# A change to a kernel

A Trainium2 kernel in raw Bass. Each change is traced through the code before it is run; then its result is given, and at the end why.

## The inputs

From the reference program:

~~~python
D_MODEL = 1024
BATCH = 1
SEQ = 256
DEPTH = 2
N_HEADS_MLA = 8
MLA_QK_NOPE = 64
MLA_QK_ROPE = 32
MLA_V = 64
MLA_Q_RANK = 768
MLA_KV_RANK = 256
MLA_QK = MLA_QK_NOPE + MLA_QK_ROPE
N_HEADS_SB = 8
SB_HEAD = 64
N_HEADS_MOBA = 8
MOBA_HEAD = 64
MOBA_BLOCK = 256
MOBA_TOPK = 3
MOBA_Q_CHUNK = 32
Q_BLOCK = 128
ROPE_THETA = 500000.0
PARTIAL_ROPE_DIM = MOBA_HEAD // 4
D_FF = 4 * D_MODEL
N_BRANCH = 3
EPS = 1e-6
NEG_INF = -1e30
W_MLA = N_HEADS_MLA * MLA_V
W_SB = N_HEADS_SB * SB_HEAD
W_MOBA = N_HEADS_MOBA * MOBA_HEAD
IN_SPLITS = (MLA_Q_RANK, MLA_KV_RANK, MLA_QK_ROPE, 3 * W_SB, 3 * W_MOBA, N_BRANCH * D_MODEL)
D_IN = sum(IN_SPLITS)
SPLIT_POINTS = [int(v) for v in np.cumsum(IN_SPLITS)[:-1]]
N_A_LAYERS = DEPTH // 2
N_B_LAYERS = DEPTH - N_A_LAYERS
N_DENSE = (DEPTH + 1) // 2
N_MOE = DEPTH // 2
ROPE_THETA_2 = 10000.0
LN_EPS = 1e-5
DN_ALPHA = (2.0 * DEPTH) ** 0.25
DN_BETA = (8.0 * DEPTH) ** -0.25
RET_HEADS = 4
RET_DK = D_MODEL // RET_HEADS
NSA_HEADS = 16
def setup_inputs(seed=0):
    out = dict(first_inputs(seed))
    for name, value in second_inputs(seed + 1).items():
        if name != "x":
            out[name + "_2"] = value
    return out
def setup_inputs(seed=0):
    import zlib
    import numpy as np
    out = dict(_drawn_inputs(seed))
    spreads = {}
    factors = {'norm1_g': 3.93,
     'q_norm_g': 8.0,
     'kv_norm_g': 8.0,
     'ret_gn_g_2': 17.796,
     'cmp_k_pe_2': 8.0,
     'cmp_k_w1_2': 2.858,
     'cmp_v_pe_2': 3.748}
    for name, (base, spread) in spreads.items():
        noise = np.random.default_rng([zlib.crc32(name.encode()), seed]).standard_normal(out[name].shape)
        drawn = base * np.exp(spread * noise) if base else spread * noise
        out[name] = __import__('jax').numpy.asarray(drawn.astype(out[name].dtype))
    for name, factor in factors.items():
        out[name] = (out[name] * factor).astype(out[name].dtype)
    return out
~~~

## The kernel

This version passes the check below. Parts that the changes do not touch are left out, as marked.

~~~python
from contextlib import ExitStack
import numpy as np
import concourse.bass as bass
from concourse import mybir
F32 = mybir.dt.float32
F32R = mybir.dt.float32r
BF16 = mybir.dt.bfloat16
I32 = mybir.dt.int32
ALU = mybir.AluOpType
ACT = mybir.ActivationFunctionType
AX = mybir.AxisListType.X
P = 128
S = 256
NT = S // P
# ... lines 15 to 19 left out
UROWS = 2
UCOLS = 512
USIZE = UROWS * UCOLS
KB = D // P
HD = 64
NH = 8
# ... lines 26 to 36 left out
NSA_H, NSA_G = 16, 4
CMP_LEN, CMP_STRIDE, N_CMP, CMP_HID = 32, 16, 15, 256
# ... lines 39 to 47 left out
    chunks, after, own = [(0, "b", i * 512, i * 512) for i in range(4)], [-2] * FIRST_MODS, [True] * FIRST_MODS
# ... lines 49 to 61 left out
MOD_CHUNKS, MOD_AFTER, MOD_OWN = modulation_schedule()
RAW_MODS = [m for m, own in enumerate(MOD_OWN) if not own]
# ... lines 64 to 70 stand in the diff
def mods_after(unit):
    return [m for m, after in enumerate(MOD_AFTER) if after == unit]
# ... lines 73 to 79 stand in the diff
                ("minus_from", P), ("minus", P), ("earlier", P), ("causal", 2 * P), ("iota", P),
                ("cmp_mask", 2 * N_CMP), ("cmp_valid", 2 * N_CMP), ("ret_cos", 2 * P), ("ret_sin", 2 * P),
# ... lines 82 to 86 left out
NCONST = _n
NFIRST = CONST_AT["minus_from"][0]
def shape_constants():
# ... lines 90 to 114 left out
    const = np.concatenate([np.asarray(parts[n], f) for n, _ in CONST_WIDTHS], axis=1)
# ... lines 116 to 123 left out
    def at(self, name, more=0):
        v = self.n.get(name, 0) + more
        for reg, stride in self.loops:
            if stride.get(name):
                v = reg * stride[name] + v
        return v
    def add(self, name, k=1):
        self.n[name] = self.n.get(name, 0) + k
# ... lines 132 to 153 left out
        unit = self.n["unit"] - 1
# ... lines 155 to 169 left out
    before, loops = dict(c.n), c.loops
# ... lines 171 to 183 left out
def program(nc, a, consts, decays, out):
    ctx = ExitStack()
    with ctx:
        def sb(name, shape, dt=F32):
            return ctx.enter_context(nc.sbuf_tensor(name, shape, dt))
        def sem(name):
            return ctx.enter_context(nc.semaphore(name))
# ... lines 191 to 193 left out
        const = sb("const", [P, NCONST])
# ... lines 195 to 201 left out
        mod_a = sb("mod_a", [P, 3 * D])
# ... lines 203 to 205 left out
        att = sb("att", [P, 6144])
# ... lines 207 to 216 left out
        ps = ctx.enter_context(nc.psum_tensor("ps", [P, 8, 512], F32))
        with ExitStack() as attentions:
            proj = attentions.enter_context(nc.sbuf_tensor("proj", [P, NT, 2560], F32))
            qT = attentions.enter_context(nc.sbuf_tensor("qT", [P, NH, S], F32))
            kT = attentions.enter_context(nc.sbuf_tensor("kT", [P, NH, S], F32))
# ... lines 222 to 230 left out
        def k_(name):
            return const[:, CONST_AT[name][0]:CONST_AT[name][1]]
# ... lines 233 to 244 left out
        job_ready = sem("job_ready")
        job_act = sem("job_act")
        job_dve = sem("job_dve")
        src_ready = sem("src_ready")
        vec_ready = sem("vec_ready")
        act_ready = sem("act_ready")
# ... lines 251 to 283 left out
        gates = mod_b[:, 0:2 * D].rearrange("p (t n) -> p t n", t=NT)
# ... lines 285 to 306 left out
        CW = NSA_G * N_CMP
# ... lines 308 to 311 left out
        cmp_hid = [att[0:CW, at:at + CMP_HID] for at in (2048, 0)]
        cmp_hidT = att[:, 2304:2304 + 2 * CW].rearrange("p (b n) -> p b n", b=2)
        cmp_hid_heads = att[:, 2560:2560 + 2 * NSA_H * N_CMP].rearrange("p (b n) -> p b n", b=2)
        cmp_w2 = mod_a[:, 0:256].rearrange("p (w b n) -> p w b n", w=2, b=2)
# ... lines 316 to 326 stand in the diff
        own_p = [att[:, i * 1024:(i + 1) * 1024] for i in range(2)]
        own_pT = [att[:, 3072 + i * 1024:3072 + (i + 1) * 1024] for i in range(2)]
# ... lines 329 to 344 left out
        def pe_program(pe, c):
            def clear(e):
                e.wait_ge(t_lo, c.at("t", 2))
                e.wait_ge(job_act, c.at("job_a", 1))
                e.wait_ge(job_dve, c.at("job_d", 1))
# ... lines 350 to 355 left out
            def unit(e, lhs, tiles, k0, banks, width, first, last, blocks=UROWS, at=0):
# ... lines 357 to 365 left out
                for t in range(tiles):
                    for j in range(blocks):
                        w = slice(j * USIZE // blocks, j * USIZE // blocks + width)
                        mm = e.matmul(ps[0:lhs[2], banks[t], at:at + width], lhs[0][:, k0 + j, t * P:t * P + lhs[2]],
                                      wlo[:, slot, w], start=False, stop=last and j == blocks - 1)
                mm.then_inc(unit_used, 1)
# ... lines 372 to 374 left out
            def half_unit(e, lhs, t, ahead, k0, bank, width, first, last, blocks=UROWS, at=0):
# ... lines 376 to 383 left out
                for j in range(blocks):
                    w = slice(j * USIZE // blocks, j * USIZE // blocks + width)
                    mm = e.matmul(ps[:, bank, at:at + width], lhs[0][:, k0 + j, t * P:(t + 1) * P], wlo[:, slot, w],
                                  start=False, stop=last and j == blocks - 1)
                return mm
            def by_tile(e, lhs, group, between={}, tell=False):
                for t in range(NT):
                    for i, (k0, banks, width, first, last, blocks, at) in enumerate(group):
                        for piece in between.get((t, i), ()):
                            piece(e)
                        mm = half_unit(e, lhs, t, i if t == 0 else 0, k0, banks[t], width, first, last, blocks, at)
# ... lines 395 to 558 left out
            def stick_sums(g):
                def piece(e):
                    source(e)
                    for b in range(2):
                        mm = e.matmul(ps[:, 4 + b, :], k_("minus_from"), stick_keep[g][:, b * 512:(b + 1) * 512],
                                      start=True, stop=g == 0)
                        if g:
                            at = (4 * b + 2 * g - 2) * P
                            past = stick_keep[0][:, at:at + 2 * P].rearrange("p (h k) -> p h k", h=2)
                            mm = e.matmul(ps[:, 4 + b, :].rearrange("p (h k) -> p h k", h=2)[:, :, P:S], k_("minus"), past,
                                          start=False, stop=True)
                    mm.then_inc(score_ready, 1)
                return piece
            def stick_outputs(v):
                def piece(e):
                    c.add("prob")
                    e.wait_ge(prob_ready, c.at("prob"))
                    for h in range(NH):
# ... lines 577 to 582 left out
                        mm = e.matmul(ps[:, 5, w], stick_p[0][:, at0:at0 + P], v(1, h), start=False, stop=True)
                    mm.then_inc(pv_ready, 1)
                return piece
            def own_scores(e, i):
# ... lines 587 to 595 left out
                for j in range(n):
                    place_ = j % 2 * per + j // 2
                    head = s * NH + h0 + bank_order(n)[place_]
                    rows_ = slice(head % 2 * HD, head % 2 * HD + HD)
                    at = place_ % per * P * (t + 1)
                    mm = e.matmul(ps[:, bank + j % 2, at:at + P * (t + 1)], qT[rows_, head // 2, t * P:(t + 1) * P],
                                  kT[rows_, kind * NSA_G + head // 4, 0:P * (t + 1)], start=False, stop=j >= n - 2)
                mm.then_inc(score_ready, 1)
# ... lines 604 to 612 left out
            def own_outputs(e, i):
                s, kind, t, h0, n = NSA_GROUPS[i]
                e.wait_ge(job_act, c.at("job_a", -1 if i < NSA_STEPS - 1 else 1))
                e.wait_ge(job_dve, c.at("job_d", -1 if i < NSA_STEPS - 1 else 1))
# ... lines 617 to 619 left out
                for place_, h in enumerate(bank_order(n)):
                    head = s * NH + h0 + h
                    at = (3 + 2 * kind) * 256 + head // 4 * HD
                    for b in range(t + 1):
                        w = slice((place_ * (t + 1) + b) * P, (place_ * (t + 1) + b + 1) * P)
                        mm = e.matmul(ps[:, 4 + t, (h0 + h) * HD:(h0 + h + 1) * HD], own_pT[i % 2][:, w],
                                      proj[:, b, at:at + HD], start=b == 0, stop=b == t)
                if h0 + n == NH:
# ... lines 628 to 638 stand in the diff
                for s in range(2):
                    def fill(e, bank):
# ... lines 641 to 650 left out
            def own_key_turns(kind):
                def piece(e):
                    source(e)
                    for g in range(0, NSA_G, 2):
                        def fill(e, bank):
                            for j in range(2):
                                for t in range(NT):
                                    at = (g + j) * P
                                    tr = e.transpose(ps[:, bank, (j * NT + t) * P:(j * NT + t + 1) * P],
                                                     key_twice[kind][:, t, at:at + P], ident)
                            return tr
                        side_job(e, fill)
                return piece
            def own_query_turns(first):
                def piece(e):
                    source(e)
                    for pair in range(first, first + 4, 2):
                        def fill(e, bank):
                            for j in range(2):
                                for t in range(NT):
                                    at = 1536 + (pair + j) * P
                                    tr = e.transpose(ps[:, bank, (j * NT + t) * P:(j * NT + t + 1) * P],
                                                     proj[:, t, at:at + P], ident)
                            return tr
# ... lines 675 to 695 stand in the diff
                    for i in range(2):
                        unit(e, lhs, tiles, 4 * i, (0, 1), wide, i == 0, i == 1, 4, part * wide)
# ... lines 698 to 711 left out
            def turn_hidden(e, kind):
                e.wait_ge(evac_dve, c.at("chunk", 2))
                if kind is RELU2:
                    e.wait_ge(job_dve, c.at("job_d", 1))
# ... lines 716 to 737 left out
            def mlp(e, src, lhs, hid, width, kind):
                wide, _, pair, tiles = kind
# ... lines 740 to 766 left out
                def at(w, *pieces):
                    c.weave.setdefault(base + SIDE + w, []).extend(pieces)
# ... lines 769 to 859 left out
            def retention(e):
                X, Y = (xh, xl, P), (yh, yl, P)
                values = c.n.get("unit", 0) + 16
                gated, projected = values + 16, values + 32
                def at(i, *pieces):
                    c.weave.setdefault(i, []).extend(pieces)
# ... lines 866 to 932 left out
            def sparse_attention(e):
                base, X = c.n.get("unit", 0), (xh, xl, P)
                def src(t, b):
                    return x[:, t, b * P:(b + 1) * P]
                def at(i, *pieces):
                    c.weave.setdefault(base + i, []).extend(pieces)
# ... lines 939 to 955 left out
                def hidden_turns(e):
# ... lines 957 to 964 left out
                def cmp_heads(e):
                    def keys(e, bank):
                        for b in range(2):
                            mm = e.matmul(ps[:, bank, 0:CW], cmp_w2_twice[:, b * P:(b + 1) * P], cmp_hidT[:, b, :],
                                          start=b == 0, stop=b == 1)
                        return mm
                    def values(e, bank):
                        for s in range(2):
                            for b in range(2):
                                mm = e.matmul(ps[0:CH, bank, s * HD:(s + 1) * HD], cmp_hid_heads[:, b, s * CH:(s + 1) * CH],
                                              cmp_w2[:, 1, b, :], start=b == 0, stop=b == 1)
                        return mm
                    e.wait_ge(job_act, c.at("job_a", 1))
                    e.wait_ge(job_dve, c.at("job_d", 1))
                    job(e, keys)
                    job(e, values)
                at(5, block_turns(1))
                at(6, block_turns(0))
                at(12, source)
# ... lines 984 to 991 stand in the diff
                        w = int(name == "v")
                        if name == "v" and i == 0:
                            source(e)
                        unit(e, (flat_h[w], flat_l[w], CW), 1, i * UROWS, (4 + w,), CMP_HID, i == 0, i == 7)
                        continue
                    if i == 0:
# ... lines 998 to 1005 stand in the diff
                turn(e, lambda t, b: work[:, t, b * P:(b + 1) * P], KB)
# ... lines 1007 to 1009 left out
            def experts(e):
# ... lines 1011 to 1020 left out
                def fill(e, bank):
                    n = 0
                    for b in range(KB):
                        for part, r in ((xh, router_h), (xh, router_l), (xl, router_h)):
                            mm = e.matmul(ps[0:N_EXP, bank, 0:S], r[:, b, :], part[:, b, :],
# ... lines 1026 to 1046 left out
                def gather(b):
                    def columns(half, part):
                        def fill(e, bank):
                            for j in range(4):
                                k = half * 4 + j
                                for t in range(NT):
                                    mm = e.matmul(ps[:, bank, j * P:(j + 1) * P], part[:, t, k * P:(k + 1) * P],
# ... lines 1054 to 1056 left out
                    def rows(t):
                        return lambda e: job(e, lambda e, bank: e.transpose(ps[:, bank, 0:P],
                                                                            onehot[b][:, t, :].bitcast(F32), ident))
# ... lines 1060 to 1145 left out
        def act_program(act, c):
            def split(e, ahead):
                slot, _ = c.slot(ahead)
                at, turn_ = c.raw_slot(ahead)
                src, ready = raw[:, at, :], raw_ready[at]
                if c.expert_slot(ahead):
                    at, turn_ = c.expert_slot(ahead)
                    src, ready = expert_raw[at], expert_ready[at]
                e.wait_ge(ready, turn_ * 16 + 16)
                e.wait_ge(unit_used, c.at("unit", ahead + 1))
                e.activation(whi[:, slot, :], src, ACT.Copy).then_inc(split_hi, 1)
# ... lines 1157 to 1208 left out
            def jobs(e, copies):
                for copy in copies:
                    side = c.parity("job")
                    c.add("job")
                    if side == 0:
                        e.wait_ge(job_ready, c.at("job"))
                        copy(e, 6).then_inc(job_act, 1)
            def plain(dst, src):
                return lambda e, bank: e.activation(dst, src(bank), ACT.Copy)
            def vec(e):
                c.add("vec")
                e.wait_ge(vec_ready, c.at("vec"))
# ... lines 1221 to 1267 left out
            def layer_norm_roots(e, units):
                pass_units(e, 1)
                ready_root(e)
                for t in range(NT):
                    vec(e)
                    e.activation(st[:, 8 + t:9 + t], st[:, t:t + 1], ACT.Sqrt).then_inc(act_ready, 1)
# ... lines 1274 to 1296 left out
            def stick_soft(g):
                def piece(e):
                    soft = stick_p[g]
                    c.add("score")
                    e.wait_ge(score_ready, c.at("score"))
                    e.activation(soft, scores_at, ACT.Abs)
                    e.drain().then_inc(act_ready, 1)
                    e.activation(soft, soft, ACT.Exp, scale=-1.0)
                    e.drain()
                    e.activation(soft, soft, ACT.Ln, bias=1.0).then_inc(act_ready, 1)
                return piece
            def stick_exponential(g):
                def piece(e):
                    c.add("score")
                    vec(e)
                    e.activation(stick_p[g], stick_lb, ACT.Exp).then_inc(prob_ready, 1)
                return piece
            def scaled_copies(dst, scale):
                def copy(h):
                    return lambda e, bank: e.activation(dst[:, h:h + 2, :], ps[:, bank, :].rearrange("p (h s) -> p h s", h=2),
# ... lines 1317 to 1327 stand in the diff
                    vec(e)
                    sc = ps[:, 2 * (i % 2):2 * (i % 2) + 2, :].rearrange("p b n -> p (b n)")
                    for place_, h in enumerate(bank_order(n)):
                        span = slice(place_ * w, (place_ + 1) * w)
                        ex = e.activation(own_p[i % 2][:, span], sc[:, span], ACT.Exp, scale=0.125,
                                          bias=nmax[:, at + place_:at + place_ + 1], accum_out=rsum[:, at + h:at + h + 1])
                    ex.then_inc(own_prob, 1)
# ... lines 1335 to 1346 stand in the diff
                e.wait_ge(unit_used, c.at("unit", RING))
                for t in range(tiles):
# ... lines 1349 to 1358 left out
            def mlp(e, hi, width, kind, end):
                steps, pair = width // kind[0], kind[2]
# ... lines 1361 to 1375 left out
            def layer(e, l):
                base = c.n.get("unit", 0)
                def at(w, *pieces):
                    c.weave.setdefault(base + SIDE + w, []).extend(pieces)
                def lat_squares(first, width, at_):
                    def piece(e):
# ... lines 1382 to 1389 left out
                        if at_:
                            r.then_inc(act_ready, 1)
# ... lines 1392 to 1394 left out
                def keys(t):
                    def piece(e):
# ... lines 1397 to 1401 left out
                        e.activation(dst, src, ACT.Copy).then_inc(key_ready, 1)
# ... lines 1403 to 1456 left out
            def retention(e):
                values = c.n.get("unit", 0) + 16
                gated, projected = values + 16, values + 32
                def at(i, *pieces):
                    c.weave.setdefault(i, []).extend(pieces)
# ... lines 1462 to 1486 left out
            def sparse_attention(e):
                base = c.n.get("unit", 0)
                def at(i, *pieces):
                    c.weave.setdefault(base + i, []).extend(pieces)
                def twice_values(e):
                    e.drain()
                    e.wait_ge(evac_dve, c.at("chunk", 2))
                    for t in range(NT):
                        src = proj[:, t, 256:512].rearrange("p (g r d) -> p g r d", g=NSA_G, r=1)
                        e.activation(work[:, t, 512:1024].rearrange("p (g r d) -> p g r d", g=NSA_G, r=2),
                                     src.broadcast_to([P, NSA_G, 2, HD]), ACT.Copy).then_inc(key_ready, 1)
                def rounded(w):
                    def piece(e):
                        vec(e)
                        e.activation(flat_h[w], flat[w], ACT.Copy).then_inc(act_ready, 1)
                    return piece
                def gelu(w):
                    def piece(e):
                        e.wait_ge(unit_used, c.at("unit", RING - 1))
                        e.activation(cmp_hid[w], ps[0:CW, 4 + w, 0:CMP_HID], ACT.Gelu_apprx_tanh).then_inc(hid_ready, 1)
                    return piece
                def heads(n):
                    return lambda e: jobs(e, own_head_turns(plain)[n:n + 2])
# ... lines 1510 to 1512 left out
                def router_rounded(e):
                    e.wait_ge(extra_small, 80)
                    e.activation(router_h, router, ACT.Copy).then_inc(act_ready, 1)
                at(4, twice_values)
                at(6, lambda e: jobs(e, [shift_copy(1, 0), None]))
                at(7, lambda e: jobs(e, [shift_copy(0, 0), None]))
                at(8, rounded(1))
                at(9, rounded(0))
                at(18, heads(4))
# ... lines 1522 to 1533 stand in the diff
                    at_, through = NSA_COLUMNS[name], c.at("unit", RING)
                    def evacuate(e, side=side, at_=at_, through=through):
                        e.wait_ge(unit_used, through)
                        read = sigmoids if at_ is None else copy_to(proj[:, 0, at_:at_ + 512])
# ... lines 1538 to 1545 left out
            def shift_copy(w, g):
                def copy(e, bank):
                    src = ps[:, bank, :].rearrange("p (g s) -> p g s", g=2)
                    e.activation(kv_shift[w][0:HD, g:g + 2, :], src[0:HD], ACT.Copy)
                    return e.activation(kv_shift[w][HD:P, g:g + 2, 0:S - 1], src[HD:P, :, 1:S], ACT.Copy)
                return copy
            def experts(e):
                turn_second(e)
                e.activation(xth, x[:, :, :], ACT.Copy).then_inc(act_ready, 1)
# ... lines 1555 to 1558 left out
                e.activation(rt[:, 0:16], rt[:, 0:16], ACT.Exp).then_inc(act_ready, 1)
# ... lines 1560 to 1562 left out
                def output(e):
                    e.wait_ge(unit_used, c.at("unit", RING))
                    for n in range(2):
                        e.activation(eh[:, n * 512:(n + 1) * 512], ps[:, 2 + n, :], ACT.Copy).then_inc(out_hi, 1)
# ... lines 1567 to 1591 left out
            act.activation(c_col[:, :], st[:, 16:24], ACT.Silu).then_inc(act_ready, 1)
            vec(act)
            act.activation(st[:, 32:128], st[:, 32:128], ACT.Sin).then_inc(act_ready, 1)
# ... lines 1595 to 1598 left out
            act.activation(st[:, 8:10], st[:, 0:2], ACT.Sqrt, bias=k_("eps"), scale=1.0 / D).then_inc(act_ready, 1)
# ... lines 1600 to 1625 left out
        def own_head_turns(plain):
            return [plain(dst[:, h:h + 2, :], lambda bank: ps[:, bank, :].rearrange("p (h s) -> p h s", h=2))
                    for dst in (kT, qT) for h in range(0, NH, 2)]
        def own_prob_turns(plain, i):
# ... lines 1630 to 1637 stand in the diff
                       for s in range(2) for t in range(NT)])
        vec_ready_last, last_root = sem("vec_ready_last"), sem("last_root")
        def dve_program(dve, c):
            def split(e, ahead):
                slot, _ = c.slot(ahead)
                src = expert_raw[c.expert_slot(ahead)[0]] if c.expert_slot(ahead) else raw[:, c.raw_slot(ahead)[0], :]
                e.wait_ge(split_hi, c.at("unit", ahead + 1))
                e.tensor_tensor(wlo[:, slot, :], src, whi[:, slot, :].bitcast(F32),
                                ALU.subtract).then_inc(split_lo, 1)
                if not c.loops and e is not SILENT:
                    for m in mods_after(c.n.get("unit", 0) + ahead):
                        add_modulation(e, m)
            def add_modulation(e, m):
# ... lines 1651 to 1658 left out
                for j in range(UROWS):
# ... lines 1660 to 1664 left out
                    else:
                        e.drain()
                        last = e.scalar_tensor_tensor(total, w[:, j, :], c_col[:, k:k + 1], total, ALU.mult, ALU.add)
                last.then_inc(mod_used, 1)
            def take_modulation(e):
# ... lines 1670 to 1674 left out
                e.tensor_tensor(buf[:, to:to + 512], ps[:, 7, :], buf[:, to:to + 512], ALU.add).then_inc(job_dve, 1)
# ... lines 1676 to 1725 left out
            def jobs(e, copies):
                for copy in copies:
                    side = c.parity("job")
                    c.add("job")
                    if side == 0:
                        c.add("job_a")
                    if side == 1:
                        e.wait_ge(job_ready, c.at("job"))
                        copy(e, 7).then_inc(job_dve, 1)
# ... lines 1735 to 1792 left out
            def row_over_heads(v, heads):
                return v.rearrange("p (o n) -> p o n", o=1).broadcast_to([P, heads, v.shape[-1]])
# ... lines 1795 to 1823 left out
                def copy(h):
                    return lambda e, bank: e.tensor_scalar(dst[:, h:h + 2, :], ps[:, bank, :].rearrange("p (h s) -> p h s", h=2),
                                                           scale, None, ALU.mult)
# ... lines 1827 to 1889 left out
                def at(w, *pieces):
                    c.weave.setdefault(base + SIDE + w, []).extend(pieces)
# ... lines 1892 to 1922 left out
                def key_rope(e):
                    rope_tiles(mb_qkv[:, :, 0:1024].rearrange("p t (h d) -> p t h d", h=2 * NH), 2 * NH, 8, cos_mb, sin_mb)
                    e.sem_inc(bias_used[0], 1)
                    to_pe(e)
# ... lines 1927 to 2185 left out
                def copy(dst):
                    return lambda e, b: e.tensor_copy(dst, ps[:, b + 1, :])
                values = c.n.get("unit", 0) + 16
                gated, projected = values + 16, values + 32
                def at(i, *pieces):
                    c.weave.setdefault(i, []).extend(pieces)
# ... lines 2192 to 2266 left out
            def act_copied(e):
                e.drain()
                e.wait_ge(job_act, c.at("job_a", 1))
            def shift_copy(w, g):
                def copy(e, bank):
                    src = ps[:, bank, :].rearrange("p (g s) -> p g s", g=2)
                    e.tensor_copy(kv_shift[w][0:HD, g:g + 2, :], src[0:HD])
                    return e.tensor_copy(kv_shift[w][HD:P, g:g + 2, 0:S - 1], src[HD:P, :, 1:S])
                return copy
            def sparse_attention(e):
                base = c.n.get("unit", 0)
                def at(i, *pieces):
                    c.weave.setdefault(base + i, []).extend(pieces)
                def rope_heads_of_tiles(first, wait=False, tell=False):
                    def piece(e):
                        if wait:
                            chunks_read_by_act(e)
                        src = proj[:, :, first:first + 256].rearrange("p t (h d) -> p t h d", h=4)
                        shape = [P, NT, 4, 32]
                        cos, sin = (k_(n).rearrange("p (t o d) -> p t o d", t=NT, o=1).broadcast_to(shape)
                                    for n in ("nsa_cos", "nsa_sin"))
                        t1, t2 = (mod_a[:, 2112 + i * 256:2368 + i * 256].rearrange("p (t h d) -> p t h d", t=NT, h=4)
                                  for i in range(2))
                        rope(e, src[:, :, :, 0:32], src[:, :, :, 32:64], cos, sin, t1, t2)
                        if tell:
                            to_pe(e)
                    return piece
                def twice(dst, first):
                    def piece(e):
                        for t in range(NT):
                            src = proj[:, t, first:first + 256].rearrange("p (g r d) -> p g r d", g=NSA_G, r=1)
                            e.tensor_copy(dst[:, t, 0:512].rearrange("p (g r d) -> p g r d", g=NSA_G, r=2),
                                          src.broadcast_to([P, NSA_G, 2, HD]))
                        to_pe(e)
                    return piece
                def small_weights(e):
# ... lines 2303 to 2308 stand in the diff
                        for b in range(2):
                            first = b * CMP_STRIDE
                            src = kv_shift[w][:, :, first:first + N_CMP * CMP_STRIDE]
# ... lines 2312 to 2323 left out
                def heads(n):
                    return lambda e: jobs(e, own_head_turns(plain)[n:n + 2])
                def values(e, bank):
# ... lines 2327 to 2332 left out
                def value_heads(e, bank):
# ... lines 2334 to 2347 left out
                at(18, heads(4), rope_heads_of_tiles(2048, True))
                at(21, rope_heads_of_tiles(2304, tell=True))
                at(24, heads(6))
# ... lines 2351 to 2366 stand in the diff
                    at_, through = NSA_COLUMNS[name], c.at("unit", RING)
                    def evacuate(e, side=side, at_=at_, through=through):
# ... lines 2369 to 2371 left out
                        e.wait_ge(unit_used, through)
                        copy_to(proj[:, 1, at_:at_ + 512])(e, 2 * side).then_inc(evac_dve, 1)
# ... lines 2374 to 2381 stand in the diff
                    return e.scalar_tensor_tensor(x[:, :, 0:512], x[:, :, 0:512], ALPHA, ps[:, b:b + 2, :], ALU.mult, ALU.add)
                chunk(e, D, read)
                half_moments(e, 0)
                side = c.parity("chunk")
                layer_norm_ahead_of_experts(e, 4, lambda t, n: ps[:, 2 * side + t, :])
# ... lines 2387 to 2399 stand in the diff
                e.drain()
                e.tensor_tensor(whole, whole, over_heads(fac[:, 0:32], 32, N_CMP), ALU.subtract)
                to_act(e)
            def cmp_weights(e):
                from_act(e)
                for t in range(NT):
                    e.tensor_tensor(cmp_p[:, t], cmp_p[:, t],
                                    row_over_heads(k_("cmp_valid")[:, t * N_CMP:(t + 1) * N_CMP], NSA_H), ALU.mult)
                e.drain()
                whole = cmp_p.rearrange("p t h n -> p (t h) n")
                e.tensor_reduce(fac[:, 0:32], whole, AX, ALU.add)
                e.drain()
                e.tensor_scalar(fac[:, 0:32], fac[:, 0:32], 1e-30, None, ALU.max)
                e.drain()
                e.reciprocal(fac[:, 0:32], fac[:, 0:32])
                e.drain()
                f = fac[:, 0:32].rearrange("p (t h) -> p t h", t=NT)
                e.tensor_tensor(f, f, nsa_gate.rearrange("p t (h k) -> p t h k", k=3)[:, :, :, 0], ALU.mult)
# ... lines 2418 to 2424 stand in the diff
                    e.wait_ge(score_ready, c.at("score"))
                    sc = ps[:, 2 * (i % 2):2 * (i % 2) + 2, :].rearrange("p b n -> p (b n)").rearrange("p (h k) -> p h k", h=n)
# ... lines 2427 to 2448 left out
                for i in range(NSA_STEPS + 3):
# ... lines 2450 to 2463 stand in the diff
                pass_units(e, 1)
# ... lines 2465 to 2618 left out
            def first_sums(e, m, half):
                total = mod_sum[:, half, :]
                e.wait_ge(first_ready[m], 16)
                for j in range(UROWS):
# ... lines 2623 to 2625 left out
                    else:
                        e.drain()
                        last = e.scalar_tensor_tensor(total, w, c_col[:, k:k + 1], total, ALU.mult, ALU.add)
# ... lines 2629 to 2681 left out
        def sp_program(sp, c):
            def load(e, src):
                slot, _ = c.raw_slot()
                if c.loops:
                    e.wait_ge(split_lo, c.at("unit", 1))
                else:
                    buffer_free(e, c.n.get("unit", 0) + mods_through(c.n.get("unit", 0) - 1))
                dst = raw[:, slot, :]
                if len(src.shape) == 3:
                    dst = dst.rearrange("p (j n) -> p j n", j=src.shape[1])[:, :, 0:src.shape[2]]
                e.dma_start(dst, src).then_inc(raw_ready[slot], 16)
                c.add("unit")
                if not c.loops and e is not SILENT:
                    unit = c.n["unit"] - 1
                    for m in mods_after(unit):
                        if not MOD_OWN[m]:
                            load_modulation(e, m)
                    for m in mods_after(unit - 1):
                        if MOD_OWN[m]:
                            load_own_modulation(e, m)
# ... lines 2702 to 2724 left out
            def rows(w, at, blocks=UROWS):
                return w[bass.ds(at, blocks * P), :].rearrange("(j p) n -> p j n", p=P)
# ... lines 2727 to 2810 left out
            sp.dma_start(const[:, 0:NFIRST], consts[:, 0:NFIRST]).then_inc(const_ready, 16)
# ... lines 2812 to 2815 left out
            for i, m in enumerate(FIRST_LOADS):
                sp.dma_start(first_raw[m], ada_rows(m)).then_inc(first_ready[m], 16)
                if i == 7:
                    sp.dma_start(x[:, :, :], a["x"].rearrange("o (t p) n -> p (o t) n", p=P)).then_inc(x_ready, 16)
            sp.wait_ge(raw_cleared, 1)
# ... lines 2821 to 2825 left out
            for kg, n in RET_OUT + [(kg, n) for n in range(2) for kg in (6, 7)]:
                load(sp, tile(a["ret_w_out_2"][0], n, kg, 8))
# ... lines 2828 to 2834 stand in the diff
                    load(sp, tile(a["nsa_w_kv_2"], NSA_COLUMNS[name] // 512, i))
                else:
                    load(sp, tile(a["nsa_w_q_2"][0], NSA_COLUMNS[name] // 512 - 3, i))
# ... lines 2838 to 2841 left out
            sp.wait_ge(x_done, 1)
            sp.dma_start(rows_out[:, 0, :], x[:, 0, :]).then_inc(stored, 16)
            for h in range(2):
                sp.wait_ge(x_done, 2 + h)
                sp.dma_start(rows_out[:, 1, h * 512:(h + 1) * 512], x[:, 1, h * 512:(h + 1) * 512]).then_inc(stored, 16)
            sp.wait_ge(stored, 48)
        def pool_program(pool, c):
# ... lines 2849 to 2885 left out
            pool.dma_start(const[:, NFIRST:], consts[:, NFIRST:]).then_inc(tables_ready, 16)
# ... lines 2887 to 2890 left out
            for i in range(4):
                after(pool, gain_a_used, "ga")
                if i == 0:
                    pool.dma_start(mod_a[:, 0:1024], decays).then_inc(extra_ready, 16)
                    pool.dma_start(mod_a[:, 1024:3072], broadcast(a["ret_gn_g_2"][0], 2048)).then_inc(extra_ready, 16)
# ... lines 2896 to 2944 left out
    const, decay = shape_constants()
# ... lines 2946 to 2959 left out
~~~

## The check

Each version is built for the chip and then run in the instruction-level simulator with its race detector on. The run must end, and the outputs must be finite and agree with the reference within bounds. A version can fail by a data race, a semaphore race, a deadlock, NaN or inf, wrong values, a read of memory that it has not written, or a refusal by the build. The simulator fills memory that was never written with NaN and refuses most reads of bytes that still belong to an earlier tile.

## Change 1, to the kernel above

~~~diff
--- before.py
+++ after.py
@@ -64,7 +64,7 @@
 OWN_MODS = [m for m, own in enumerate(MOD_OWN) if own and m >= FIRST_MODS]
 RAW_OF_MOD = {m: MOD_AFTER[m] + 1 + i for i, m in enumerate(RAW_MODS)}
 MOD_OF_RAW = {r: m for m, r in RAW_OF_MOD.items()}
-FIRST_EXPERT_UNIT = 482
+FIRST_EXPERT_UNIT = 479
 FIRST_EXPERT_RAW = FIRST_EXPERT_UNIT + len(RAW_MODS)
 def mods_through(unit):
     return sum(MOD_AFTER[m] <= unit for m in RAW_MODS)
@@ -73,7 +73,7 @@
 HEAD_GROUPS = [(0, 0, NH), (1, 0, NH // 2), (1, NH // 2, NH // 2)]
 NSA_UNITS = [(name, int(i)) for name, i in (u.split(".") for u in (
     "kv0.0 kv0.1 kv0.2 kv0.3 q0.0 q0.1 q0.2 q0.3 q1.0 q1.1 v.0 v.1 q1.2 v.2 v.3 q1.3 v.4 v.5 kv1.0 v.6 v.7 kv1.1 k.0 k.1 "
-    "kv1.2 k.2 k.3 kv1.3 k.4 kv2.0 k.5 kv2.1 kv2.2 kv2.3 k.6 k.7 gates.0 gates.1 gates.2 gates.3").split())]
+    "kv1.2 k.2 k.3 kv1.3 k.4 k.5 gates.0 k.6 k.7 kv2.0 kv2.1 kv2.2 kv2.3").split())]
 NSA_COLUMNS = {"kv0": 0, "kv1": 512, "kv2": 1024, "q0": 1536, "q1": 2048, "gates": None}
 TWO_PI = 2.0 * np.pi
 CONST_WIDTHS = [("ident", P), ("ones", P), ("inv_mla", 16), ("inv_mb", 8), ("eps", 1),
@@ -316,11 +316,11 @@
         pe_col = mod_a[:, 256:288].rearrange("p (w b) -> p w b", w=2)
         router = mod_a[:, 512:576].rearrange("p (k n) -> p k n", k=KB)
         nsa_gate = mod_a[:, 1024:1120].rearrange("p (t n) -> p t n", t=NT)
-        kc = mod_a[:, 1280:1280 + CW]
+        kc = mod_a[:, 1280:1280 + 2 * CW].rearrange("p (g o n) -> p g o n", g=NSA_G, o=2)
         cmp_p = mod_a[:, 1408:1408 + NT * NSA_H * N_CMP].rearrange("p (t h n) -> p t h n", t=NT, h=NSA_H)
         fac = mod_a[:, 2048:2112]
         cmp_w2_twice = mod_a[:, 576:832]
-        key_twice = [att[:, at:at + 1024].rearrange("p (t n) -> p t n", t=NT) for at in (3072, 4096)]
+        key_twice = [att[:, at:at + 1024].rearrange("p (t n) -> p t n", t=NT) for at in (3072,)] + [proj[:, :, 1536:2048]]
         CH = NH * N_CMP
         cmp_pT = [att[0:CH, 2560 + s * S:2560 + (s + 1) * S] for s in range(2)]
         cmp_v = [att[0:CH, 5120 + s * 512:5120 + (s + 1) * 512] for s in range(2)]
@@ -628,11 +628,10 @@
                     mm.then_inc(pv_ready, 1)
             def cmp_scores(e):
                 for t in range(NT):
-                    for h in range(NSA_H):
-                        rows_ = slice(h % 2 * HD, h % 2 * HD + HD)
-                        at = (t * NH + h // 2) * N_CMP
-                        mm = e.matmul(ps[:, 4 + h % 2, at:at + N_CMP], qT[rows_, h // 2, t * P:(t + 1) * P],
-                                      kc[rows_, h // 4 * N_CMP:(h // 4 + 1) * N_CMP], start=True, stop=True)
+                    for pair in range(NH):
+                        at = (t * NH + pair) * 2 * N_CMP
+                        mm = e.matmul(ps[:, 4, at:at + 2 * N_CMP], qT[:, pair, t * P:(t + 1) * P],
+                                      kc[:, pair // 2].rearrange("p o n -> p (o n)"), start=True, stop=True)
                 mm.then_inc(score_ready, 1)
             def cmp_outputs(e):
                 source(e)
@@ -675,21 +674,23 @@
                         side_job(e, fill)
                 return piece
             def own_attention(e):
+                clear(e)
+                cmp_scores(e)
                 chunks_read(e)
-                e.wait_ge(job_act, c.at("job_a"))
-                e.wait_ge(job_dve, c.at("job_d"))
                 for i in range(NSA_STEPS + 2):
+                    if i == 3:
+                        e.wait_ge(job_act, c.at("job_a", 1))
+                        e.wait_ge(job_dve, c.at("job_d", 1))
                     if i < NSA_STEPS:
                         own_scores(e, i)
-                    if i == 0:
-                        clear(e)
-                        cmp_scores(e)
                     if i == 2:
                         cmp_outputs(e)
                     if 0 < i <= NSA_STEPS:
                         own_turns(e, i - 1)
                     if i > 1:
                         own_outputs(e, i - 2)
+                    if i == 2:
+                        own_key_turns(1)(e)
             def step_in(e, lhs, kind, part, pieces={}):
                 wide, _, _, tiles = kind
                 if kind is SWIGLU:
@@ -984,8 +985,8 @@
                 at(17, own_query_turns(0))
                 at(23, own_query_turns(4))
                 at(32, own_key_turns(0))
-                at(37, own_key_turns(1), hidden_turns)
-                at(39, cmp_heads)
+                at(34, hidden_turns)
+                at(35, cmp_heads)
                 first_chunk(e, src, X)
                 for name, i in NSA_UNITS[4:]:
                     if name in ("v", "k"):
@@ -998,8 +999,12 @@
                         side = c.parity("chunk")
                         e.wait_ge(evac_act, c.at("chunk", 1))
                         e.wait_ge(evac_dve, c.at("chunk", 1))
-                    unit(e, X, NT, i * UROWS, (2 * side, 2 * side + 1), 48 if name == "gates" else UCOLS, i == 0, i == 3)
-                    if i == 3:
+                    banks = (2 * side, 2 * side + 1)
+                    if name == "gates":
+                        unit(e, X, NT, 0, banks, 48, True, True, KB)
+                    else:
+                        unit(e, X, NT, i * UROWS, banks, UCOLS, i == 0, i == 3)
+                    if i == 3 or name == "gates":
                         c.add("chunk")
                 own_attention(e)
                 source(e)
@@ -1317,11 +1322,9 @@
                                                         ACT.Copy, scale=scale)
                 return lambda e: jobs(e, [copy(h) for h in range(0, 4, 2)])
             def own_attention(e):
-                jobs(e, cmp_heads(plain))
-                def cmp_exponentials():
-                    c.add("score")
-                    vec(e)
-                    e.activation(cmp_p, cmp_p, ACT.Exp).then_inc(act_ready, 1)
+                c.add("score")
+                vec(e)
+                e.activation(cmp_p, cmp_p, ACT.Exp).then_inc(act_ready, 1)
                 def exponentials(i):
                     s, kind, t, h0, n = NSA_GROUPS[i]
                     at, w = kind * 16 + t * NH + h0, P * (t + 1)
@@ -1335,12 +1338,12 @@
                 for i in range(NSA_STEPS + 1):
                     if i < NSA_STEPS:
                         exponentials(i)
-                    if i == 0:
-                        cmp_exponentials()
                     if i == 2:
                         jobs(e, cmp_jobs(plain))
                     if i > 0:
                         jobs(e, own_prob_turns(plain, i - 1))
+                    if i == 2:
+                        jobs(e, own_head_turns(plain)[2:4])
                 c.add("score", NSA_STEPS)
             def activate(e, kind, bank=0):
                 wide, tiles = kind[0], kind[3]
@@ -1522,12 +1525,13 @@
                 at(21, gelu(1))
                 at(24, heads(6))
                 at(33, heads(0))
-                at(36, gelu(0))
-                at(38, heads(2), lambda e: jobs(e, hidden_heads(plain)))
+                at(33, gelu(0))
+                at(35, lambda e: jobs(e, hidden_heads(plain)))
+                at(36, lambda e: jobs(e, cmp_heads()))
                 at(30, router_rounded)
                 for name, i in NSA_UNITS:
                     pass_units(e, 1, {0: [turn_second]} if name == "kv0" and i == 0 else {})
-                    if name in ("v", "k") or i < 3:
+                    if name in ("v", "k") or i < 3 and name != "gates":
                         continue
                     side = c.parity("chunk")
                     c.add("chunk")
@@ -1630,8 +1634,13 @@
             return [plain(own_pT[i % 2][:, half * 512:(half + 1) * 512], lambda bank: ps[:, bank, :]) for half in range(2)]
         def hidden_heads(copy):
             return [copy(cmp_hidT, lambda bank: ps[:, bank, 0:2 * CW].rearrange("p (b n) -> p b n", b=2)), None]
-        def cmp_heads(copy):
-            return [copy(kc, lambda bank: ps[:, bank, 0:CW]), None]
+        def cmp_heads():
+            def copy(e, bank):
+                for o in range(2):
+                    rows_ = slice(o * HD, (o + 1) * HD)
+                    r = e.activation(kc[rows_, :, o, :], ps[rows_, bank, 0:CW].rearrange("p (g n) -> p g n", g=NSA_G), ACT.Copy)
+                return r
+            return [copy, None]
         def cmp_jobs(plain):
             return ([plain(cmp_pT[s], lambda bank: ps[0:CH, bank, 0:S]) for s in range(2)]
                     + [plain(work[:, t, s * 512:(s + 1) * 512], lambda bank: ps[:, bank, :])
@@ -2303,6 +2312,7 @@
                     e.wait_ge(extra_small, 80)
                     e.tensor_copy(cmp_w2_twice.rearrange("p (b r d) -> p b r d", b=2, r=2),
                                   cmp_w2[:, 0].rearrange("p b (r d) -> p b r d", r=1).broadcast_to([P, 2, 2, HD]))
+                    e.tensor_scalar(mod_a[:, 1280:1280 + 2 * CW], const[:, 0:2 * CW], 0.0, None, ALU.mult)
                 def windows(w):
                     def piece(e):
                         act_copied(e)
@@ -2351,16 +2361,15 @@
                 at(29, rope_heads_of_tiles(512, True))
                 at(30, twice(key_twice[0], 512))
                 at(33, heads(0))
-                at(34, rope_heads_of_tiles(1024, True))
-                at(35, twice(key_twice[1], 1024))
-                at(38, heads(2), lambda e: jobs(e, [None, value_heads]))
+                at(35, lambda e: jobs(e, [None, value_heads]))
+                at(36, lambda e: jobs(e, [None, values]))
                 def router_remainder(e):
                     from_act(e)
                     e.tensor_tensor(router_l, router, router_h.bitcast(F32), ALU.subtract)
                 at(31, router_remainder)
                 for name, i in NSA_UNITS:
                     pass_units(e, 1, {0: [turn_second]} if name == "kv0" and i == 0 else {})
-                    if name in ("v", "k") or i < 3:
+                    if name in ("v", "k") or i < 3 and name != "gates":
                         continue
                     side = c.parity("chunk")
                     c.add("chunk")
@@ -2374,8 +2383,7 @@
                     c.pending = evacuate
                 c.pending(e)
                 c.pending = None
-                jobs(e, [None, values])
-                own_attention(e)
+                own_attention(e, rope_heads_of_tiles(1024, True), twice(key_twice[1], 1024))
                 to_pe(e)
                 turn(e, yh, yl, KB)
                 def read(e, b):
@@ -2387,13 +2395,10 @@
             def cmp_scores(e):
                 c.add("score")
                 e.wait_ge(score_ready, c.at("score"))
-                n = NH * N_CMP
+                n = NSA_H * N_CMP
                 for t in range(NT):
-                    for odd in range(2):
-                        sc = ps[:, 4 + odd, t * n:(t + 1) * n].rearrange("p (h k) -> p h k", h=NH)
-                        e.scalar_tensor_tensor(cmp_p[:, t].rearrange("p (h o) n -> p h o n", o=2)[:, :, odd], sc, 0.125,
-                                               row_over_heads(k_("cmp_mask")[:, t * N_CMP:(t + 1) * N_CMP], NH),
-                                               ALU.mult, ALU.add)
+                    e.scalar_tensor_tensor(cmp_p[:, t], ps[:, 4, t * n:(t + 1) * n].rearrange("p (h k) -> p h k", h=NSA_H), 0.125,
+                                           row_over_heads(k_("cmp_mask")[:, t * N_CMP:(t + 1) * N_CMP], NSA_H), ALU.mult, ALU.add)
                 e.drain()
                 whole = cmp_p.rearrange("p t h n -> p (t h) n")
                 e.tensor_reduce(fac[:, 0:32], whole, AX, ALU.max)
@@ -2418,7 +2423,8 @@
                 e.drain()
                 e.tensor_tensor(whole, whole, over_heads(fac[:, 0:32], 32, N_CMP), ALU.mult)
                 to_pe(e)
-            def own_attention(e):
+            def own_attention(e, key_rope, key_twice_):
+                cmp_scores(e)
                 def greatest(i):
                     s, kind, t, h0, n = NSA_GROUPS[i]
                     c.add("score")
@@ -2450,14 +2456,17 @@
                     if i < NSA_STEPS:
                         greatest(i)
                     if i == 0:
-                        cmp_scores(e)
+                        cmp_weights(e)
                     if i == 1:
-                        cmp_weights(e)
+                        key_rope(e)
                     if i == 2:
+                        key_twice_(e)
                         jobs(e, cmp_jobs(plain))
                         act_copied(e)
                     if 0 < i <= NSA_STEPS:
                         jobs(e, own_prob_turns(plain, i - 1))
+                    if i == 2:
+                        jobs(e, own_head_turns(plain)[2:4])
                     if i > 2 and (i - 3) % 3 != 1:
                         output(i - 3)
             def experts(e):
@@ -2828,7 +2837,7 @@
             mlp(sp, a["ffn_w_in_2"][0], a["ffn_w_out_2"][0], D_FF2, SWIGLU)
             for name, i in NSA_UNITS:
                 if name == "gates":
-                    load(sp, rows(a["nsa_w_gates"], i * UROWS * P))
+                    load(sp, rows(a["nsa_w_gates"], 0, KB))
                 elif name in ("v", "k"):
                     load(sp, rows(a[f"cmp_{name}_w1_2"], i * UROWS * P)[:, :, 0:CMP_HID])
                 elif name[:2] == "kv":
~~~

### Trace

1. Hunks in order.
- `FIRST_EXPERT_UNIT` 482 → 479.
- `NSA_UNITS`: gates become one unit; kv2 moves last.
- `kc` becomes [P,4,2,15] at mod_a 1280:1400. `key_twice[1]` moves to proj columns 1536:2048.
- PE `cmp_scores`: 16 matmuls of 128 rows by 30 columns, bank 4 only.
- PE `own_attention`: `clear` and `cmp_scores` go first; a full job wait at i==3; key turns of kind 1 at i==2.
- PE weaves: `hidden_turns` at 34, `cmp_heads` at 35; gates use KB blocks.
- ACT: compressed exponential first; kT head jobs at i==2; gelu(0) at 33, hidden jobs at 35, cmp jobs at 36.
- `cmp_heads()`: two half-partition copies.
- DVE: zero write of kc; weaves at 35 and 36; `cmp_scores` first, `cmp_weights` at i==0, rope at i==1, twice and head jobs at i==2.
- SP: one gates load with 8 blocks.

2. Unit count. The old list has 24 + 16 = 40 entries, the new one 24 + 13 = 37. So 482 − 3 = 479 agrees. New indices: kv1.3 = 27, k.4 = 28, k.5 = 29, gates = 30, k.6 = 31, k.7 = 32, kv2.0 to kv2.3 = 33 to 36. `modulation_schedule` is left out, so its dependence on unit numbers cannot be traced.

3. Gates unit. SP loads `rows(a["nsa_w_gates"], 0, KB)`, shape [128,8,48]. `load` views the 1024-wide slot as j=8, n=128 and takes 0:48. PE uses `slice(j * USIZE // blocks, ...+ width)` = j·128 to j·128+48, blocks 0 to 7, with `lhs[0][:, k0 + j, ...]` = 0 to 7. The layouts agree. Columns 48:128 of each block are split but never read by a matmul.

4. Chunk order. Chunks are kv0, q0, q1, kv1, gates, kv2 on sides 1,0,1,0,1,0. PE, ACT and DVE all add a chunk at `i == 3` or gates: the ACT and DVE condition `i < 3 and name != "gates"` no longer skips gates.0. At kv2.0 PE waits for `c.at("chunk", 1)`. The "all read" wait is `c.at("chunk", 2)`, so +1 means all but the latest: kv1 is out of banks 0,1 while gates may still sit in 2,3. Can `own_scores(0)` overwrite kv2 in banks 0,1? `chunks_read(e)` still stands before it. The DVE side of gates is in left-out lines.

5. Gelu and hidden jobs. ACT gelu(1) at 21 follows v.7 at 20 with `RING - 1`; gelu(0) at 33 follows k.7 at 32 by the same distance. PE order: key turns 0 at 32, hidden jobs at 34, keys and values at 35. ACT order: heads(0), gelu(0), hidden at 35, cmp at 36. DVE: heads(0), value_heads at 35, values at 36. Job order and parity match. Is there a cycle at PE 35, which waits for all jobs? ACT and DVE must reach their piece 35. Before that they need only splits for slots freed by earlier units, and `job_ready` from PE 34. Their jobs for PE 35 sit at 36, so no backward wait appears. Index 36 is the last unit, so that weave key exists.

6. kc contents. `tensor_scalar(mod_a[:, 1280:1280 + 2 * CW], const[:, 0:2 * CW], 0.0, ...)` reads 120 columns of ident, finite, and writes zeros. CW = 60, so kc ends at 1400, below cmp_p at 1408; nsa_gate ends at 1120. ACT then fills rows 0:64 with o=0 and rows 64:128 with o=1. Can the ACT copy overtake the zero write? DVE writes zeros next to `cmp_w2_twice`, and later DVE jobs come after it on the same engine. PE waits `job_dve` in `cmp_heads` before the keys matmul, and ACT waits `job_ready`. That chain orders them. Each copy keeps the same partitions on both sides, and SBUF and PSUM operands of ScalarE are legal.

7. Matmul values. Pair p holds heads 2p (rows 0:64) and 2p+1 (rows 64:128). Group is p//2, equal to the old h//4. The block-diagonal right side gives columns 0:15 for the even head and 15:30 for the odd one. The last offset is (8+7)·30 = 450, ending at 480 ≤ 512: one bank. DVE reads `t * n` with n = 240 as 16 heads by 15, the same head order as `cmp_p[:, t]`. Each matmul is a complete group, so `start=True` clearing bits of the whole bank (the Trainium skill, PSUM page) harms nothing: no later matmul accumulates there.

8. Bank 4 hazards. Before `cmp_scores`, bank 4 held the k accumulation; gelu(0) read it and hidden_turns depended on that. `clear` also waits for every job, covering kc, qT and cmp_v. The next writer is `own_outputs(0)` at i==2, which depends on probabilities whose maxima DVE computed after `cmp_scores`. The DVE reads are therefore over.

9. Score, vector and source counts. PE increments score_ready for cmp first, then step 0; DVE and ACT both take cmp first. `to_act` order is cmp, greatest(0), and ACT's `vec` calls follow that. `from_act` in `cmp_weights` sees the compressed exponential. PE sources: `cmp_outputs`, then `own_key_turns(1)`. DVE `to_pe`: `cmp_weights` at i==0, `twice` at i==2. They match.

10. Loop by hand. i=0: scores(0) against `greatest(0)` and weights. i=1: scores(1), turns(0); DVE runs the rope after `chunks_read_by_act`. i=2: PE does scores(2), cmp_outputs, turns(1), outputs(0), key turns; ACT and DVE do cmp_jobs, prob turns 1, then `own_head_turns(plain)[2:4]`, writing kT 4:8. PE's job order agrees. i=3: PE waits for all jobs, whose copies sit in ACT and DVE trip 2 and need only scores(2), already issued. No cycle. i=13: only outputs(11), unchanged if NSA_STEPS is 12.

11. Does any of steps 0 to 2 read kT 4:8 early? `own_scores` uses `kind * NSA_G + head // 4`. NSA_GROUPS is left out; HEAD_GROUPS has three entries, and three steps per (s, kind) fits `(i - 3) % 3` in the output schedule. With that nesting the first three are kind 0 and step 3 is the first possible kind 1. The printed lines suggest this, but the definition itself is hidden.

12. key_twice[1] in proj 1536:2048. Those columns are q0, whose last PE reader is `own_query_turns(0)` at 17. Own outputs read 768:1024 and 1280:1536, so there is no overlap. The old att region 4096:5120 would have clashed with own_pT[1], now avoided. In-place rope touches only 1024:1280, and its temporaries 2112:2624 miss fac and cmp_p. Rope result to `twice`: same engine, so completion needs a fence. The Trainium skill's Vector page warns that the automatic DRAIN does not protect a read-after-write. Between them stand the prob-turn copy and `greatest(2)`, whose body and handoff are partly hidden; no unfenced adjacency is printed.

13. Removed waits. The former `job_a`/`job_d` waits before the loop are replaced by the stronger ones in `clear`. The former post-gates `jobs(e, [None, values])` and ACT `cmp_heads` are both moved to 36, so neither is lost or doubled.

14. Weighing. No fault follows from the printed lines. The riskiest new access is PE's read of kT 4:8 at step 3, closed by `e.wait_ge(job_act, c.at("job_a", 1))` and its DVE twin at i == 3, given kind 0 for the first three groups. Remaining doubt lies in hidden group order, the modulation schedule and the DVE gates branch. The forecast is a pass.

Verdict before the run: it passes the check (chance of passing: 79 in 100).

### Result

The version passed the check. It also gave the right result on a Trainium2 chip.

## Why change 1 passed

A near version failed with a data race:

~~~text
RaceCondition: Single-core race (core 0)
WRITE(kT) without proper synchronization with prior op READ(kT) which is PE instruction #7313, but this WRITE is only synchronized with PE instructions through #7304.
Prior Instruction I-10592 :  PE Matmult out=[dt.float32@ps_set+1152:[[4096, 128], [1, 128]]] in=[dt.float32@kT_set+1024:[[2048, 64], [1, 128]], dt.float32@qT_set+256:[[2048, 64], [1, 128]]] start_tensor_calc=False stop_tensor_calc=False tile_size=(64, 128) tile_position=(0, 0) 
[cut]
~~~

From that version to this one:

~~~diff
--- before.py
+++ after.py
@@ -679,4 +679,7 @@
                 chunks_read(e)
                 for i in range(NSA_STEPS + 2):
+                    if i == 3:
+                        e.wait_ge(job_act, c.at("job_a", 1))
+                        e.wait_ge(job_dve, c.at("job_d", 1))
                     if i < NSA_STEPS:
                         own_scores(e, i)
~~~

The easiest break was `kT` heads 4:8. The change moves their fill to trip 2: PE transposes in `own_key_turns(1)(e)`, then ACT and DVE copy with `jobs(e, own_head_turns(plain)[2:4])`. PE reads them in `own_scores` through `kind * NSA_G + head // 4`.

The near version went straight from trip 2 to `own_scores(e, 3)`. Its message names a PE read at `kT_set+1024`. With 256 columns per head index, that is index 4, so kind 1, group 0. `qT_set+256` on 64 rows at position (0, 0) is head 2, t = 0. Output `ps_set+1152` is bank 2, column 128, which fits odd step 3. The message calls the read the prior op, and the write was ordered only with PE instructions through #7304, not with read #7313. Nothing put the copy before the read. The writer is likely the job copy of heads 4:6; the visible message names no engine.

This version puts `e.wait_ge(job_act, c.at("job_a", 1))` and `e.wait_ge(job_dve, c.at("job_d", 1))` at `i == 3`, before `own_scores`. The copies raise these semaphores with `then_inc(job_act, 1)` and `then_inc(job_dve, 1)`. The rule comes from the Trainium skill: engines synchronize only through semaphores, and a consumer on another engine must wait for the producer's completion. The near version was not run on the chip.

The trace in hindsight. The forecast was right. Steps 10 and 14 decided it: the job waits at `i == 3` order the copies before step 3's scores.

Step 10 is false in "need only scores(2)": the copies also wait for `job_ready`, raised by PE's jobs, and ACT's trip 2 also needs the `vec_ready` handoff. The printed order still shows no cycle. Step 5 has the same fault in "need only splits": before piece 35, ACT and DVE also run `heads(0)` at 33, which waits for `job_ready` from PE's key turns at 32. That PE work comes before its piece 35, so its conclusion stands.

Step 11 guessed at the hidden `NSA_GROUPS`; the message shows a kind 1, t = 0 read of head 2 in bank 2, which fits step 3, and the pass with the wait at `i == 3` agrees. The pass settles in the simulator the doubts resting on left-out lines: the modulation schedule (step 2), the DVE gates branch and `chunks_read` (step 4), where `small_weights` runs (step 6), and the rope handoff (step 12).

To carry over. When a fill of an operand is moved inside the loop whose later trips read it, find the first trip that reads it and check that the reader waits for the copies' completion on every engine that makes them.
